# A change to a kernel

A Trainium2 kernel in raw Bass. Each change is traced through the code before it is run; then its result is given, and at the end why.

## The inputs

From the reference program:

~~~python
D_MODEL = 1024
BATCH = 1
SEQ = 256
DEPTH = 1
D_MIX = D_MODEL
CONV_CH = D_MIX // 2
CONV_WIDTH = 31
FOX_HEADS = 8
FOX_HEAD_DIM = 64
FOX_WIDTH = FOX_HEADS * FOX_HEAD_DIM
Q_BLOCK = 128
N_MEM = 256
MEM_HEADS = 4
MEM_HEAD_DIM = 128
MEM_INNER = MEM_HEADS * MEM_HEAD_DIM
D_FF = 4 * D_MODEL
EPS = 1e-6
NEG_INF = -1e30
IN_COLS = 2 * CONV_CH + 3 * FOX_WIDTH + FOX_HEADS
N_META = 16
D_MIX_2 = 2 * D_MODEL
SSD_HEAD_DIM = 64
SSD_HEADS = 24
D_SSD = SSD_HEADS * SSD_HEAD_DIM
SSD_GROUPS = 4
SSD_STATE = 128
SSD_CONV = 4
SSD_CHUNK = 128
D_XBC = D_SSD + 2 * SSD_GROUPS * SSD_STATE
D_SC = D_MIX_2 - D_SSD
SC_CONV = 3
D_IN = D_SSD + D_XBC + SSD_HEADS + 3 * D_SC
PEER_HEADS = 8
PEER_KEYS = 128
PEER_EXPERTS = PEER_KEYS * PEER_KEYS
PEER_TOPK = 16
PEER_QDIM = 256
PEER_HALF = PEER_QDIM // 2
PEER_BLOCK = 512
_drawn_inputs = setup_inputs
def setup_inputs(seed=0):
    out = dict(first_inputs(seed))
    for name, value in second_inputs(seed + 1).items():
        if name != "x":
            out[name + "_2"] = value
    return out
def setup_inputs(seed=0):
    import zlib
    import numpy as np
    out = dict(_drawn_inputs(seed))
    spreads = {}
    factors = {'conv_ln_b': 3.039, 'conv_ssd_b_2': 4.47, 'd_skip_2': 4.028, 'g_ffn_2': 3.04}
    for name, (base, spread) in spreads.items():
        noise = np.random.default_rng([zlib.crc32(name.encode()), seed]).standard_normal(out[name].shape)
        drawn = base * np.exp(spread * noise) if base else spread * noise
        out[name] = __import__('jax').numpy.asarray(drawn.astype(out[name].dtype))
    for name, factor in factors.items():
        out[name] = (out[name] * factor).astype(out[name].dtype)
    return out
~~~

## The kernel

This version passes the check below. Parts that the changes do not touch are left out, as marked.

~~~python
from contextlib import ExitStack
import numpy as np
import concourse.bass as bass
from concourse import mybir
P = 128
F32 = mybir.dt.float32
F32R = mybir.dt.float32r
U32 = mybir.dt.uint32
BF16 = mybir.dt.bfloat16
ACT = mybir.ActivationFunctionType
ALU = mybir.AluOpType
AX_X = mybir.AxisListType.X
D = 1024
KT = D // P
T = 256
TT = T // P
EPS = 1e-6
NEG = -1e30
SLOTS = 4
# ... lines 20 to 25 left out
META = 16
# ... lines 27 to 32 left out
SC_T = 4
TM = META + T
# ... lines 35 to 55 left out
COL = {}
# ... lines 57 to 81 left out
        self.eng, self.sem, self.n = eng, sem, 0
# ... lines 83 to 86 left out
    def wait(self, n=None):
        self.eng.wait_ge(self.sem, self.n if n is None else n)
def build(nc, stream, gain_cols, cols, rows, post_gains, x, mem, meta, keys_in, out, h2_spill):
    ctx = ExitStack()
    with ctx:
        def sb(name, shape, dt=F32):
            return ctx.enter_context(nc.sbuf_tensor(name, shape, dt))
        def ps(name, shape):
            return ctx.enter_context(nc.psum_tensor(name, shape, F32))
        def sem(name):
            return ctx.enter_context(nc.semaphore(name))
# ... lines 98 to 101 left out
        X = sb("X", [P, TT, D])
        xh_at = (nc.sbuf_base + 31) // 32 * 32
        xh = sb("xh", [P, KT, TM], F32R)
        xl = sb("xl", [P, KT, TM], F32R)
        ident = sb("ident", [P, P])
        masks_at = (nc.sbuf_base + 31) // 32 * 32
        upper = sb("upper", [P, P])
# ... lines 109 to 114 stand in the diff
        choice_at = (nc.sbuf_base + 31) // 32 * 32
        picks = sb("picks", [P, 3, T])
        numbers = sb("numbers", [P, KEYS])
        arena_at = (nc.sbuf_base + 31) // 32 * 32
        arena = sb("arena", [P, 32 * BLK])
        def at(name, shape, offset, dt=F32, base=None):
            return nc.alloc_sbuf_tensor_at(name, shape, dt, offset=(arena_at if base is None else base) + offset)
        colp = at("colp", [P, N_COLS], 0)
        rowp = at("rowp", [P, N_ROWS], 2304)
        rowg = at("rowg", [P, 3, D], 8768)
# ... lines 125 to 129 left out
        UP = at("UP", [P, CT, CONV_W - 1 + T], 50752)
        CV = at("CV", [P, CT, T], 55328)
        SQ = at("SQ", [P, CT, T], 59424)
        xn = at("xn", [P, 3, D], 63520)
# ... lines 134 to 146 left out
        mlp_act = at("mlp_act", [P, 2, T], 52800)
# ... lines 148 to 153 stand in the diff
        m2h = at("m2h", [P, 16, T], 40576, F32R)
        m2l = at("m2l", [P, 16, T], 56960, F32R)
        XB = at("XB", [P, XBC_T, 3 + TM], 79904)
        XS = at("XS", [P, XBC_T, TM], 102432)
        XT = at("XT", [P, 3, D_SSD], 79904)
        BN = at("BN", [P, 2, 4 * P], 98336)
        XDT = at("XDT", [P, TT, D_SSD], 40576)
        XDD = at("XDD", [P, D_SSD], 56960)
        XDM = at("XDM", [META, D_SSD], 63104)
# ... lines 163 to 190 left out
        peer_ah = at("peer_ah", [P, 2, T], 0, F32R, base=x_at)
        peer_al = at("peer_al", [P, 2, T], 2048, F32R, base=x_at)
        fin_x = at("fin_x", [P, TT, D], 0)
        fin_g = at("fin_g", [P, D], 8192)
        fin_t = at("fin_t", [P, TT, D], 12288)
        fin_j = at("fin_j", [P, TT, D], 20480)
        Y = ps("Y", [P, TT, D])
        AO = ps("AO", [P, 2, 512])
        M = ps("M", [P, 2, 512])
# ... lines 200 to 203 left out
        landed = [sem(f"landed{s}") for s in range(SLOTS)]
        split_hi, split_lo = sem("split_hi"), sem("split_lo")
        w_used = sem("w_used")
        a_free = sem("a_free")
        x_in, mem_in, par_in, row_in = [sem(f"x_in{j}") for j in range(TT)], sem("mem_in"), sem("par_in"), sem("row_in")
        gain_in, rowg_in, y_half = sem("gain_in"), sem("rowg_in"), sem("y_half")
# ... lines 210 to 212 left out
        thin_prod, thin_out = sem("thin_prod"), sem("thin_out")
# ... lines 214 to 220 stand in the diff
        conv_pad = sem("conv_pad")
# ... lines 222 to 228 left out
        post_ss, post_rstd, post_y, x_ready = sem("post_ss"), sem("post_rstd"), sem("post_y"), sem("x_ready")
# ... lines 230 to 249 left out
        ln_var, ln_rstd, fin_rstd = sem("ln_var"), sem("ln_rstd"), sem("fin_rstd")
        fin_in, fin_ss, fin_y, stored = sem("fin_in"), sem("fin_ss"), sem("fin_y"), sem("stored")
        LAST = {k: STREAM[k] + n for k, n in (("qk", 8), ("ag", 8), ("v", 4), ("mk", 4), ("mv", 4), ("wout", 8),
# ... lines 253 to 269 left out
        def down_block(b0, c, n):
# ... lines 271 to 297 stand in the diff
        groups += [("mem", h, 0) for h in range(MEM_H)]
        def members(g):
            kind, n, m = groups[g]
            if kind == "first":
# ... lines 302 to 305 left out
        def peaks(g, first, i=None):
# ... lines 307 to 365 left out
        def _(act):
            step = Steps(act, act_step)
            act.dma_start(gain[:, :], gain_cols).then_inc(gain_in, 16)
            def split(b0, j, i=0):
# ... lines 370 to 372 left out
                if not (type(i) is int and 4 * i + b < 4):
                    act.wait_ge(w_used, i * 4 + (b - 3))
# ... lines 375 to 378 left out
            def mem_scale():
                for k, (src, r, c) in enumerate(pieces()):
                    nc.scalar.activation(xn[0:r, k, :], src, ACT.Square,
                                         accum_out=stat[0:r, k:k + 1]).then_inc(norm_ss, 1)
# ... lines 383 to 386 left out
            def mem_part(k, q):
                _, r, c = pieces()[k]
                g = 2 * k + q
                act.wait_ge(norm_turned, g + 1)
                for i in range(4):
                    kt = 4 * q + i
# ... lines 393 to 414 stand in the diff
                if func is ACT.Copy and type(scale) is float and scale == 1.0:
# ... lines 416 to 428 stand in the diff
                act.wait_ge(thin_prod, i + 1)
                nc.scalar.copy(thin_t[0:width, 0:n], M[0:width, 1, 0:n]).then_inc(thin_out, 1)
# ... lines 431 to 438 left out
            for j in range(8):
# ... lines 440 to 443 left out
                if j == 2:
# ... lines 445 to 447 left out
                    nc.scalar.activation(stat[:, 32:48], stat[:, 32:48], ACT.Ln, bias=1.0).then_inc(f_ln, 1)
# ... lines 449 to 470 left out
            for s in range(8):
# ... lines 472 to 475 left out
                if s == 7:
# ... lines 477 to 481 left out
                    nc.scalar.activation(SQ[:, :, :], CV[:, :, :], ACT.Square).then_inc(ln_sq, 1)
# ... lines 483 to 489 left out
            nc.scalar.activation(UP[:, 0, 0:T], UP[:, 0, 0:T], ACT.Sqrt).then_inc(ln_rstd, 1)
            split(STREAM["wout"] + 4, 1)
            act.wait_ge(ln_y, 1)
            for c in range(CT + 1):
                if c < CT:
                    nc.scalar.activation(SQ[:, c, :], CV[:, c, :], ACT.Silu,
                                         bias=colp[:, COL["ln_b"] + c:COL["ln_b"] + c + 1],
                                         scale=colp[:, COL["ln_g"] + c:COL["ln_g"] + c + 1]).then_inc(ln_silu, 1)
                if c:
                    act.wait_ge(ln_silu, c)
                    nc.scalar.copy(mixh[:, c - 1, :], SQ[:, c - 1, :]).then_inc(ln_hi, 1)
# ... lines 501 to 521 stand in the diff
                split(STREAM["mq"] + 4, j)
                if j:
                    exponents(g0 + j - 1)
            evac("mq", 3, MQ[:, 3, :], scale=-MEM_D ** -0.5)
# ... lines 526 to 535 left out
            turned_back(g0 + 3)
# ... lines 537 to 543 stand in the diff
                def hidden(s, i):
                    b = b0 if type(i) is int and i + s == 0 else b0 + 2 * s - 1
                    act.wait_ge(w_used, i * 4 + (b + 1))
                    nc.scalar.activation(hid[:, s, :], AO[:, s, 0:T], func).then_inc(a_free, 1)
                def high(s, i):
                    act.wait_ge(hid_prod, i * 2 + (base + s + 1))
                    nc.scalar.copy(ah[:, s, :], act_[:, s, :]).then_inc(hid_hi, 1)
# ... lines 551 to 563 left out
                for s in range(2):
# ... lines 565 to 567 left out
                    high(s, i)
# ... lines 569 to 577 stand in the diff
                split(STREAM["xbc"] + 4, j)
# ... lines 579 to 581 left out
            step(nc.scalar.activation(dtz[0:META, 1, 0:24], dtz[0:META, 1, 0:24], ACT.Exp))
# ... lines 583 to 586 left out
            nc.scalar.activation(dtz[0:META, 1, 0:24], dtz[0:META, 1, 0:24], ACT.Ln, bias=1.0).then_inc(dt_ln, 1)
            nc.scalar.activation(dtz[:, 1, 24:72], dtz[:, 1, 24:72], ACT.Ln, bias=1.0).then_inc(dt_ln, 1)
# ... lines 589 to 658 left out
            for j in range(14):
                split(STREAM["wout2"] + 4, j)
                for k in range(6):
                    if TURN_AT[k] == j:
                        c, q = divmod(k, 3)
# ... lines 664 to 670 stand in the diff
                nc.scalar.copy(SCO[:, :, hs, :], M[:, hs % 2, 0:T].rearrange("p (j k) -> p j k", j=TT))\
# ... lines 672 to 678 left out
            def hidden(c, b, s, i=0):
                act.wait_ge(w_used, i * 4 + (b + 1))
# ... lines 681 to 742 left out
            def second(c, s, i, slot):
                act.wait_ge(w_used, c + (TAIL - 1 - (type(c) is int and c == 0)))
# ... lines 745 to 747 left out
            for w in range((KEYS - PAIRED) // WIN):
# ... lines 749 to 756 left out
                if ends[1]:
                    for s in range(4):
                        c = 4 * (g1 - 1) + s
# ... lines 760 to 773 stand in the diff
            def split(b0, j, i=0):
                b = b0 + j
                dve.wait_ge(split_hi, i * 4 + (b + 1))
                s = b % SLOTS
                nc.vector.tensor_tensor(wl[:, s, :], raw[:, s, :], wh[:, s, :].bitcast(F32), ALU.subtract)\
                    .then_inc(split_lo, 1)
# ... lines 780 to 782 left out
            def mem_part(k, q):
                _, r, c = pieces()[k]
                g = 2 * k + q
                dve.wait_ge(norm_hi, g + 1)
                for i in range(4):
                    kt = 4 * q + i
                    ins = nc.vector.scalar_tensor_tensor(
                        out=ml[:, kt, c:c + r], in0=M[:, g % 2, P * i:P * i + r],
# ... lines 791 to 827 stand in the diff
            dve.wait_ge(thin_hi, 1)
            nc.vector.tensor_tensor(thin_l[:, :], colp[:, COL["w_f"]:COL["w_f"] + THIN], thin_h[:, :].bitcast(F32),
                                    ALU.subtract).then_inc(thin_lo, 1)
# ... lines 831 to 836 left out
            def conv(k):
                w, c = taps[k]
                src = UP[:, c, w:w + T]
                if w == 0:
                    dve.wait_ge(conv_pad, c + 2)
                    nc.vector.tensor_scalar(CV[:, c, :], src, col("conv_w", c * CONV_W), col("conv_b", c),
                                            ALU.mult, ALU.add).then_inc(conv_step, 1)
# ... lines 844 to 931 left out
            nc.vector.scalar_tensor_tensor(out=CV[:, :, :], in0=AO[:, 0, 0:T][:, None, :].to_broadcast([P, CT, T]),
                                           scalar=-1.0 / CONV_CH, in1=CV[:, :, :], op0=ALU.mult,
                                           op1=ALU.add).then_inc(ln_xc, 1)
# ... lines 935 to 938 left out
            nc.vector.tensor_scalar(v, AO[:, 1, 0:T], 1.0 / CONV_CH, EPS, ALU.mult, ALU.add).then_inc(ln_var, 1)
# ... lines 940 to 945 left out
            for c in range(CT):
                dve.wait_ge(ln_hi, c + 1)
                nc.vector.tensor_tensor(mixl[:, c, :], SQ[:, c, :], mixh[:, c, :].bitcast(F32), ALU.subtract)\
                    .then_inc(ln_lo, 1)
# ... lines 950 to 964 stand in the diff
            g0 = FOX_GROUPS
# ... lines 966 to 971 left out
            split(STREAM["mq"] + 4, 3)
# ... lines 973 to 979 stand in the diff
            values_low(g0 + 2)
# ... lines 981 to 983 left out
            norm(3)
# ... lines 985 to 990 left out
            def mlp(name, n, hid, act_, ah, al, func, free_base, base):
# ... lines 992 to 1011 left out
                for s in range(2):
# ... lines 1013 to 1017 left out
# ... lines 1018 to 1024 stand in the diff
# ... lines 1025 to 1219 left out
            for j in range(14):
# ... lines 1221 to 1223 left out
                for k in range(6):
                    if TURN_AT[k] == j:
                        c, q = divmod(k, 3)
                        dve.wait_ge(y_hi, k + 1)
                        nc.vector.tensor_tensor(m2l[:, 4 * q:4 * q + 4, P * c:P * c + P],
# ... lines 1229 to 1240 stand in the diff
                return [(SCO[:, j, hs, :], V16[:, j, hs, :], I16[:, j, hs, :]) for j in range(TT)]
# ... lines 1242 to 1246 left out
            for j in range(17):
                hs = j - 1
                if hs >= 0:
                    dve.wait_ge(s_out, hs + 1)
                    for vals, top, pos in lists(hs):
                        first = step(nc.vector.max(top[:, 0:8], vals))
                if hs >= 1:
                    find_second(hs - 1, seen)
                if hs >= 0:
                    step.wait(first)
# ... lines 1257 to 1392 left out
            for w in range((KEYS - PAIRED) // WIN):
# ... lines 1394 to 1403 left out
                if ends[1]:
                    for s in range(4):
# ... lines 1406 to 1418 stand in the diff
            nc.gpsimd.memset(ones[:, :], 1.0).then_inc(consts, 1)
            nc.gpsimd.memset(ident[:, :], 0.0).then_inc(consts, 1)
# ... lines 1421 to 1433 left out
            def inverse_root(dst, src, n, done):
                step(nc.gpsimd.tensor_scalar(dst, src, 1.0 / n, EPS, ALU.mult, ALU.add))
# ... lines 1436 to 1452 stand in the diff
                inverse_root(stat[:, 8 + k:9 + k], stat[:, k:k + 1], D, norm_rstd)
# ... lines 1454 to 1456 left out
            for n, (j, m) in enumerate(((0, later), (1, ones), (1, later))):
                nc.gpsimd.tensor_tensor(DEC[:, :, n, :], zf[:, j, :][:, :, None].to_broadcast([P, FOX_H, P]),
                                        m[:, None, :].to_broadcast([P, FOX_H, P]), ALU.mult).then_inc(dec_done, 1)
            for p in range(3):
# ... lines 1461 to 1467 stand in the diff
                r, o, dst = (META, 96, XDM) if c == 0 else (P, 48, XDD)
                nc.gpsimd.tensor_tensor(dst[0:r, :].rearrange("p (h d) -> p h d", h=SSD_H),
# ... lines 1470 to 1509 left out
            group_norm(0)
# ... lines 1511 to 1526 stand in the diff
                return nc.tensor.matmul(o, a, b, start=start, stop=stop)
            def wide(name, j, rh, rl, n, i=0):
# ... lines 1529 to 1531 left out
                pe.wait_ge(split_lo, i * 4 + (b + 1))
                if not (type(i) is int and 4 * i + e < 2):
                    pe.wait_ge(a_free, i * 4 + (e - 1))
                wide_products(s, e % 2, rh, rl, n).then_inc(w_used, 1)
# ... lines 1536 to 1544 left out
            def flat(s, outs, ah, al, offs, first, last):
                for j in range(len(outs)):
                    for n, o in enumerate(offs):
                        mm(outs[j][n], ah[j], wh[:, s, o:o + 512], first, False)
                        mm(outs[j][n], ah[j], wl[:, s, o:o + 512], False, False)
                        ins = mm(outs[j][n], al[j], wh[:, s, o:o + 512], False, last)
                return ins
            Y4 = [[Y[:, j, 0:512], Y[:, j, 512:1024]] for j in range(TT)]
            def flat_stage(name, kts, ah, al, ready):
                for i, kt in enumerate(kts[:-2]):
# ... lines 1555 to 1557 left out
                    flat(b % SLOTS, Y4, [ah[:, kt, P * j:P * j + P] for j in range(TT)],
                         [al[:, kt, P * j:P * j + P] for j in range(TT)], (0, 512), i == 0, False)\
                        .then_inc(w_used, 1)
                m = len(kts) - 2
                last_two(name, lambda i: ah[:, kts[m + i], :], lambda i: al[:, kts[m + i], :], lambda i: ready(m + i))
            def half_block(b0, half, ah, al, c0, k):
                pe.wait_ge(split_lo, b0 + k + 1)
                for q in range(2):
                    kt = 2 * k + q
# ... lines 1567 to 1570 left out
                ins.then_inc(w_used, 1)
            def mem_part(k, q):
                _, r, _ = pieces()[k]
# ... lines 1574 to 1577 left out
                for i in range(4):
                    kt = 4 * q + i
# ... lines 1580 to 1604 stand in the diff
                    ins = mm(o, l, xh[:, kt, 0:cols], False, kt == KT - 1)
# ... lines 1606 to 1623 stand in the diff
                    e = slice(at + width * kt, at + width * kt + width)
                    mm(o, thin_h[:, e], xh[:, kt, 0:n], kt == 0, False)
                    mm(o, thin_l[:, e], xh[:, kt, 0:n], False, False)
                    ins = mm(o, thin_h[:, e], xl[:, kt, 0:n], False, kt == KT - 1)
# ... lines 1628 to 1747 left out
            def mlp(name, n, ah, al, base):
                b0 = STREAM[name]
                def up(s, i, bank):
                    b = b0 + 2 * s - 1
                    pe.wait_ge(split_lo, i * 4 + (b + 1))
                    pe.wait_ge(a_free, i * 2 + (A_BASE[name] + s - 1))
                    wide_products(b % SLOTS, bank, xh, xl, T).then_inc(w_used, 1)
                def down(b, s, i, first, last):
                    pe.wait_ge(split_lo, i * 4 + (b + 1))
                    pe.wait_ge(hid_lo, i * 2 + (base + s + 1))
                    flat(b % SLOTS, Y4, [ah[:, s, P * j:P * j + P] for j in range(TT)],
                         [al[:, s, P * j:P * j + P] for j in range(TT)], (0, 512), first, last).then_inc(w_used, 1)
# ... lines 1760 to 1763 left out
                with pe.Fori(1, n // 2 - 1) as i:
                    for s in range(2):
                        up(s + 1, i, (s + 1) % 2)
# ... lines 1767 to 1773 stand in the diff
            pe.wait_ge(a_free, A_BASE["xbc"])
            norm(4)
            first_wide(4, TM)
            wide("xbc", 1, xh, xl, TM)
# ... lines 1778 to 1788 left out
            a1, a2, a0 = dtz[:, 3, 24:48], dtz[:, 3, 48:72], dtz[0:META, 3, 0:24]
            mm(M[:, 1, 0:24], upper[:, :], a1, True, True)
            mm(M[:, 1, 24:48], upper[:, :], a2, True, True)
            mm(M[:, 1, 48:72], later[:, :], a1, True, True)
# ... lines 1793 to 1799 stand in the diff
                if n >= len(turned):
                    return
                _, r, t0, q = turned[n]
# ... lines 1803 to 1815 left out
            def sc_wide(n):
                b = STREAM["sc"] + n
                pe.wait_ge(split_lo, b + 1)
# ... lines 1819 to 1978 left out
            def down(n, b, s, i, first, last):
                pe.wait_ge(split_lo, i * 4 + (b + 1))
                pe.wait_ge(hid_lo, n + (FF_CHUNKS + 1))
                flat(b % SLOTS, Y4, [peer_ah[:, s, P * j:P * j + P] for j in range(TT)],
                     [peer_al[:, s, P * j:P * j + P] for j in range(TT)], (0, 512), first, last).then_inc(w_used, 1)
# ... lines 1984 to 1994 left out
                    down(i * 4 + (PAIRED + s), TAIL + s, s % 2, i, False, False)
# ... lines 1996 to 2008 stand in the diff
    from concourse.bass_utils import run_bass_kernel_spmd as _run
    a = {k: np.asarray(v) for k, v in inputs.items()}
    def wide_blocks(w):
        return w.reshape(KT, P, -1, P).transpose(2, 1, 0, 3).reshape(-1, P, BLK)
# ... lines 2013 to 2067 left out
~~~

## The check

Each version is built for the chip and then run in the instruction-level simulator with its race detector on. The run must end, and the outputs must be finite and agree with the reference within bounds. A version can fail by a data race, a semaphore race, a deadlock, NaN or inf, wrong values, a read of memory that it has not written, or a refusal by the build. The simulator fills memory that was never written with NaN and refuses most reads of bytes that still belong to an earlier tile. The race detector takes semaphore waits and drains, with what follows from them, as order. Queue order serves between TensorE's matmuls and transposes, except in the row-tile case below; on another engine it does not order a compute instruction's write after an earlier compute instruction's read, whatever the distance. It also counts as data races, when nothing orders them, two engines on one PSUM bank and 32-partition quadrant, reads included; two matmuls from different row tiles of one tiling mode into one bank and quadrant; and two Pool instructions in which different Q7 cores both read or both write the same 16 partitions, the cores being counted from each operand's start partition. A wait on an engine's compute instruction covers its earlier compute instructions. Most reads of SBUF or PSUM bytes last written under another tensor's name are refused, padding included.

## Change 1, to the kernel above

~~~diff
--- before.py
+++ after.py
@@ -109,6 +109,7 @@
         later = sb("later", [P, P])
         ones = sb("ones", [P, P])
         neg_half = sb("neg_half", [P, 1])
+        eps = sb("eps", [P, 1])
         ranks = sb("ranks", [P, 2, TOPK], BF16)
         gain = sb("gain", [P, GAINS * KT])
         stat = sb("stat", [P, 48])
@@ -148,6 +149,7 @@
         mlp_ah = at("mlp_ah", [P, 2, T], 54848, F32R)
         mlp_al = at("mlp_al", [P, 2, T], 56896, F32R)
         metax = at("metax", [META, D], 126976)
+        junk = at("junk", [P, D], 75808)
         SCX = at("SCX", [P, 3 * SC_T, TM], 8768)
         SP = at("SP", [P, SC_T, 2 + TM], 21824)
         Z = at("Z", [P, TT, D_SSD], 28288)
@@ -214,7 +216,12 @@
         vec_step, act_step, pool_step = sem("vec_step"), sem("act_step"), sem("pool_step")
         norm_ss, norm_rstd, norm_scaled = sem("norm_ss"), sem("norm_rstd"), sem("norm_scaled")
         norm_turned, norm_hi, norm_lo = sem("norm_turned"), sem("norm_hi"), sem("norm_lo")
-        tile_ss, tile_rstd, tile_scaled = sem("tile_ss"), sem("tile_rstd"), sem("tile_scaled")
+        eps_in, half_rows = sem("eps_in"), sem("half_rows")
+        tile_ss, tile_eps, tile_root = sem("tile_ss"), sem("tile_eps"), sem("tile_root")
+        tile_rstd, tile_scaled = sem("tile_rstd"), sem("tile_scaled")
+        meta_ss, meta_rstd, meta_scaled = sem("meta_ss"), sem("meta_rstd"), sem("meta_scaled")
+        meta_turned, meta_hi, meta_lo = sem("meta_turned"), sem("meta_hi"), sem("meta_lo")
+        post_eps, post_root, fin_eps, fin_root = (sem(n) for n in ("post_eps", "post_root", "fin_eps", "fin_root"))
         tile_turned, tile_hi, tile_lo = sem("tile_turned"), sem("tile_hi"), sem("tile_lo")
         first_rows = sem("first_rows")
         v_out, f_prod, mv_out = sem("v_out"), sem("f_prod"), sem("mv_out")
@@ -271,27 +278,18 @@
             return b0 + 2 * c + 2 if c < n - 1 else b0 + 2 * n - 1
         def pieces():
             return [(memx[:, j, :], P, j * P) for j in range(TT)]
-        TILES = {0: (0, 1), 2: (0, 1), 3: (0, 1), 4: (2, 0, 1), 5: (0, 1)}
-        TILE_BASE = {}
-        n_tiles = 0
-        for n in (0, 2, 3, 4, 5):
-            TILE_BASE[n] = n_tiles
-            n_tiles += len(TILES[n])
-        SCALED = {}
-        for n, k in ((0, 0), (0, 1), (2, 0), (2, 1), (4, 2), (3, 0), (3, 1), (4, 0), (4, 1), (5, 0), (5, 1)):
-            SCALED[n, k] = len(SCALED) + 1
+        NORMS = (0, 2, 3, 4, 5)
+        HALVES = (slice(0, D // 2), slice(D // 2, D))
         FIRST = {0: "ag", 2: "mq", 3: "mlp", 4: "xbc", 5: "wq"}
         STAGE_BEFORE = {2: "wout", 3: "mo", 4: "mlp", 5: "wout2"}
-        def tile(n, k):
-            if k == 2:
-                return metax[:, :], META, 0
-            return X[:, k, :], P, P * k + (META if n == 4 else 0)
-        def turn_bank(n, i, k):
-            if k == 2:
-                return M[:, i // 4, P * (i % 4):P * (i % 4) + P]
+        def turn_bank(n, i):
             e = A_BASE[FIRST[n]] % 2
             return [AO[:, e, :], AO[:, 1 - e, :], M[:, 0, :], M[:, 1, :], Y[:, 0, 0:512], Y[:, 0, 512:],
-                    Y[:, 1, 0:512], Y[:, 1, 512:]][i][:, 0:P]
+                    Y[:, 1, 0:512], Y[:, 1, 512:]][i]
+        def meta_bank(i):
+            return M[:, i // 4, P * (i % 4):P * (i % 4) + META]
+        def token_cols(n):
+            return slice(META, META + T) if n == 4 else slice(0, T)
         groups = [("first", 0, 0), ("second", 0, 0), ("second", 0, 1),
                   ("first", 1, 0), ("second", 1, 0), ("second", 1, 1)]
         FOX_GROUPS = len(groups)
@@ -393,22 +391,39 @@
                     ins = nc.scalar.activation(mh[:, kt, c:c + r], M[:, g % 2, P * i:P * i + r], ACT.Copy,
                                                scale=gain[:, KT + kt:KT + kt + 1])
                 ins.then_inc(norm_hi, 1)
-            def tile_square(n, k):
-                src, r, _ = tile(n, k)
-                nc.scalar.activation(xn[0:r, k, :], src, ACT.Square,
-                                     accum_out=stat[0:r, k:k + 1]).then_inc(tile_ss, 1)
-            def tile_high(n, k):
-                _, r, c = tile(n, k)
+            def tile_squares(n, ready):
+                q = NORMS.index(n)
+                ready(0)
+                nc.scalar.activation(junk[:, :], X[:, 0, :], ACT.Square, scale=D ** -0.5,
+                                     accum_out=stat[:, 0:1]).then_inc(tile_ss, 1)
+                act.wait_ge(tile_ss, 3 * q + 1)
+                nc.scalar.activation(stat[:, 8:9], stat[:, 0:1], ACT.Sqrt, bias=eps[:, :]).then_inc(tile_root, 1)
+                for m, h in enumerate(HALVES):
+                    ready(1 + m)
+                    nc.scalar.activation(junk[:, h], X[:, 1, h], ACT.Square, scale=D ** -0.5,
+                                         accum_out=stat[:, 1 + 2 * m:2 + 2 * m]).then_inc(tile_ss, 1)
+                act.wait_ge(tile_ss, 3 * q + 3)
+                act.wait_ge(tile_eps, q + 1)
+                nc.scalar.activation(stat[:, 9:10], stat[:, 3:4], ACT.Sqrt, bias=stat[:, 11:12]).then_inc(tile_root, 1)
+            def tile_high(n):
                 for i in range(KT):
-                    act.wait_ge(tile_turned, KT * (TILE_BASE[n] + TILES[n].index(k)) + (KT if k == 2 else i + 1))
-                    nc.scalar.activation(xh[:, i, c:c + r], turn_bank(n, i, k)[:, 0:r], ACT.Copy,
+                    act.wait_ge(tile_turned, KT * NORMS.index(n) + i + 1)
+                    nc.scalar.activation(xh[:, i, token_cols(n)], turn_bank(n, i)[:, 0:T], ACT.Copy,
                                          scale=gain[:, n * KT + i:n * KT + i + 1]).then_inc(tile_hi, 1)
             def norm(n, ready):
-                for k in range(TT):
-                    ready(k)
-                    tile_square(n, k)
-                for k in range(TT):
-                    tile_high(n, k)
+                tile_squares(n, ready)
+                tile_high(n)
+            def meta_square():
+                nc.scalar.activation(xn[0:META, 2, :], metax[:, :], ACT.Square,
+                                     accum_out=stat[0:META, 2:3]).then_inc(meta_ss, 1)
+            def meta_high():
+                act.wait_ge(meta_turned, 1)
+                for i in range(KT):
+                    ins = nc.scalar.activation(xh[:, i, 0:META], meta_bank(i), ACT.Copy,
+                                               scale=gain[:, 4 * KT + i:4 * KT + i + 1])
+                ins.then_inc(meta_hi, 1)
+            def root_table():
+                nc.scalar.activation(stat[:, 15:16], eps[:, :], ACT.Sqrt)
             def evac(name, j, dest, n=T, scale=1.0, i=0, func=ACT.Copy):
                 e = A_BASE[name] + j
                 act.wait_ge(w_used, i * 4 + (STREAM[name] + j + 1))
@@ -416,13 +431,12 @@
                     nc.scalar.copy(dest, AO[:, e % 2, 0:n]).then_inc(a_free, 1)
                 else:
                     nc.scalar.activation(dest, AO[:, e % 2, 0:n], func, scale=scale).then_inc(a_free, 1)
-            for k in range(TT):
-                act.wait_ge(x_in[k], 16)
-                tile_square(0, k)
+            act.wait_ge(eps_in, 1)
+            root_table()
+            tile_squares(0, lambda m: act.wait_ge(x_in[min(m, 1)], 16))
             act.wait_ge(gain_in, 16)
             split(0, 0)
-            tile_high(0, 0)
-            tile_high(0, 1)
+            tile_high(0)
             for j in range(1, SLOTS):
                 split(0, j)
             def thin_copy(i, width, n):
@@ -501,21 +515,30 @@
             for j in range(2, 6):
                 split(STREAM["wout"] + 4, j)
             def post(p):
-                for j in range(TT):
-                    if j == 0:
-                        act.wait_ge(first_rows, p + 1)
+                root_table()
+                act.wait_ge(first_rows, p + 1)
+                nc.scalar.activation(junk[:, :], Y[:, 0, :], ACT.Square, scale=D ** -0.5,
+                                     accum_out=stat[:, 4:5]).then_inc(post_ss, 1)
+                act.wait_ge(post_ss, 3 * p + 1)
+                nc.scalar.activation(stat[:, 12:13], stat[:, 4:5], ACT.Sqrt, bias=eps[:, :]).then_inc(post_root, 1)
+                for m, h in enumerate(HALVES):
+                    if m == 0:
+                        act.wait_ge(half_rows, p + 1)
                     else:
                         act.wait_ge(w_used, LAST[STAGE_BEFORE[p + 2]])
-                    nc.scalar.activation(xn[:, j, :], Y[:, j, :], ACT.Square,
-                                         accum_out=stat[:, 4 + j:5 + j]).then_inc(post_ss, 1)
+                    nc.scalar.activation(junk[:, h], Y[:, 1, h], ACT.Square, scale=D ** -0.5,
+                                         accum_out=stat[:, 5 + m:6 + m]).then_inc(post_ss, 1)
+                act.wait_ge(post_ss, 3 * p + 3)
+                act.wait_ge(post_eps, p + 1)
+                nc.scalar.activation(stat[:, 13:14], stat[:, 6:7], ACT.Sqrt, bias=stat[:, 7:8]).then_inc(post_root, 1)
             def held_back(name):
                 for b in (LAST[name] - 2, LAST[name] - 1):
                     split(b + 4, 0)
             post(0)
-            norm(2, lambda k: act.wait_ge(x_ready, k + 1))
+            norm(2, lambda m: act.wait_ge(x_ready, 0 + m + 1))
             held_back("wout")
             act.wait_ge(meta_in, 16)
-            tile_square(4, 2)
+            meta_square()
             g0 = FOX_GROUPS
             for j in range(3):
                 evac("mq", j, MQ[:, j, :], scale=-MEM_D ** -0.5)
@@ -537,7 +560,7 @@
             values_high(g0 + 3)
             split(STREAM["mo"] + 4, 1)
             post(1)
-            norm(3, lambda k: act.wait_ge(x_ready, 2 + k + 1))
+            norm(3, lambda m: act.wait_ge(x_ready, 3 + m + 1))
             held_back("mo")
             def mlp(name, n, hid, act_, ah, func, base):
                 b0 = STREAM[name]
@@ -569,9 +592,9 @@
                     if s == 0:
                         split(b0 + 2 * c + 4, 0)
             mlp("mlp", FF_CHUNKS, mlp_hid, mlp_act, mlp_ah, ACT.Copy, 0)
-            tile_high(4, 2)
+            meta_high()
             post(2)
-            norm(4, lambda k: act.wait_ge(x_ready, 4 + k + 1))
+            norm(4, lambda m: act.wait_ge(x_ready, 6 + m + 1))
             held_back("mlp")
             for j in range(4):
                 evac("xbc", j, XB[:, j, 3:], TM)
@@ -664,7 +687,8 @@
                         act.wait_ge(y_turn, k + 1)
                         nc.scalar.copy(m2h[:, 4 * q:4 * q + 4, P * c:P * c + P],
                                        M[:, k % 2, :].rearrange("p (k t) -> p k t", k=4)).then_inc(y_hi, 1)
-            norm(5, lambda k: act.wait_ge(x_ready, 6 + k + 1))
+            root_table()
+            norm(5, lambda m: act.wait_ge(x_ready, 9 + m + 1))
             held_back("wout2")
             def score_out(hs):
                 act.wait_ge(s_prod, hs + 1)
@@ -760,14 +784,25 @@
                         second(c, s, g1 - 1, c + PAIRED - AHEAD)
                 if w + PAIRED // WIN + 2 < WINDOWS:
                     gates_in(w + PAIRED // WIN + 2)
-            for j in range(TT):
-                act.wait_ge(fin_y, j + 1)
-                nc.scalar.activation(fin_j[:, j, :], fin_t[:, j, :], ACT.Square,
-                                     accum_out=stat[:, 4 + j:5 + j]).then_inc(fin_ss, 1)
-            for j in range(TT):
-                act.wait_ge(fin_y, 2 + j + 1)
-                act.dma_start(out[:, j, :], fin_x[:, j, :]).then_inc(stored, 16)
-            act.wait_ge(stored, 32)
+            root_table()
+            act.wait_ge(fin_y, 1)
+            nc.scalar.activation(fin_j[:, 0, :], fin_t[:, 0, :], ACT.Square, scale=D ** -0.5,
+                                 accum_out=stat[:, 4:5]).then_inc(fin_ss, 1)
+            act.wait_ge(fin_ss, 1)
+            nc.scalar.activation(stat[:, 12:13], stat[:, 4:5], ACT.Sqrt, bias=eps[:, :]).then_inc(fin_root, 1)
+            for m, h in enumerate(HALVES):
+                act.wait_ge(fin_y, 2 + m)
+                nc.scalar.activation(fin_j[:, 1, h], fin_t[:, 1, h], ACT.Square, scale=D ** -0.5,
+                                     accum_out=stat[:, 5 + m:6 + m]).then_inc(fin_ss, 1)
+            act.wait_ge(fin_ss, 3)
+            act.wait_ge(fin_eps, 1)
+            nc.scalar.activation(stat[:, 13:14], stat[:, 6:7], ACT.Sqrt, bias=stat[:, 7:8]).then_inc(fin_root, 1)
+            act.wait_ge(fin_y, 4)
+            act.dma_start(out[:, 0, :], fin_x[:, 0, :]).then_inc(stored, 16)
+            for m, h in enumerate(HALVES):
+                act.wait_ge(fin_y, 5 + m)
+                act.dma_start(out[:, 1, h], fin_x[:, 1, h]).then_inc(stored, 16)
+            act.wait_ge(stored, 48)
         @block.vector
         def _(dve):
             step = Steps(dve, vec_step)
@@ -791,37 +826,50 @@
                         scalar=gain[:, KT + kt:KT + kt + 1],
                         in1=mh[:, kt, c:c + r].bitcast(F32), op0=ALU.mult, op1=ALU.subtract)
                 ins.then_inc(norm_lo, 1)
+            def inverse(c, done):
+                return nc.vector.reciprocal(stat[:, c:c + 1], stat[:, c:c + 1]).then_inc(done, 1)
             def tile_scale(n, k):
-                src, r, _ = tile(n, k)
-                dve.wait_ge(tile_rstd, SCALED[n, k])
-                nc.vector.tensor_scalar(xn[0:r, k, :], src, stat[0:r, 8 + k:9 + k], None, ALU.mult)\
-                    .then_inc(tile_scaled, 1)
-            def tile_low(n, k, first=0, last=KT):
-                _, r, c = tile(n, k)
-                for i in range(first, last):
-                    dve.wait_ge(tile_hi, KT * (TILE_BASE[n] + TILES[n].index(k)) + (KT if k == 2 else i + 1))
+                q = NORMS.index(n)
+                dve.wait_ge(tile_root, 2 * q + k + 1)
+                inverse(8 + k, tile_rstd)
+                dve.wait_ge(tile_rstd, 2 * q + k + 1)
+                for h in HALVES if k else (slice(0, D),):
+                    nc.vector.tensor_scalar(xn[:, k, h], X[:, k, h], stat[:, 8 + k:9 + k], None, ALU.mult)\
+                        .then_inc(tile_scaled, 1)
+            def tile_low(n):
+                for i in range(KT):
+                    dve.wait_ge(tile_hi, KT * NORMS.index(n) + i + 1)
                     nc.vector.scalar_tensor_tensor(
-                        out=xl[:, i, c:c + r], in0=turn_bank(n, i, k)[:, 0:r],
+                        out=xl[:, i, token_cols(n)], in0=turn_bank(n, i)[:, 0:T],
                         scalar=gain[:, n * KT + i:n * KT + i + 1],
-                        in1=xh[:, i, c:c + r].bitcast(F32), op0=ALU.mult, op1=ALU.subtract).then_inc(tile_lo, 1)
+                        in1=xh[:, i, token_cols(n)].bitcast(F32), op0=ALU.mult, op1=ALU.subtract).then_inc(tile_lo, 1)
             def norm(n):
                 tile_scale(n, 0)
-                tile_low(n, 0, 0, 2)
                 tile_scale(n, 1)
-                tile_low(n, 0, 2, KT)
-                tile_low(n, 1)
+                tile_low(n)
+            def meta_scale():
+                dve.wait_ge(meta_rstd, 1)
+                nc.vector.tensor_scalar(xn[0:META, 2, :], metax[:, :], stat[0:META, 10:11], None, ALU.mult)\
+                    .then_inc(meta_scaled, 1)
+            def meta_low():
+                dve.wait_ge(meta_hi, 1)
+                for i in range(KT):
+                    ins = nc.vector.scalar_tensor_tensor(
+                        out=xl[:, i, 0:META], in0=meta_bank(i), scalar=gain[:, 4 * KT + i:4 * KT + i + 1],
+                        in1=xh[:, i, 0:META].bitcast(F32), op0=ALU.mult, op1=ALU.subtract)
+                ins.then_inc(meta_lo, 1)
             def held_back(name):
                 for b in (LAST[name] - 2, LAST[name] - 1):
                     split(b + 4, 0)
             def col(name, k):
                 return colp[:, COL[name] + k:COL[name] + k + 1]
+            nc.vector.memset(eps[:, :], EPS).then_inc(eps_in, 1)
             nc.vector.memset(UP[:, :, 0:CONV_W - 1], 0.0).then_inc(conv_pad, 1)
             dve.wait_ge(gain_in, 16)
             tile_scale(0, 0)
             tile_scale(0, 1)
             split(0, 0)
-            tile_low(0, 0)
-            tile_low(0, 1)
+            tile_low(0)
             for j in range(1, SLOTS):
                 split(0, j)
             dve.wait_ge(par_in, 16)
@@ -950,15 +998,30 @@
             for j in range(2, 6):
                 split(STREAM["wout"] + 4, j)
             def post(p):
+                def weighed_rows(k, h):
+                    nc.vector.tensor_tensor(xn[:, k, h], Y[:, k, h], rowg[:, p, h], ALU.mult).then_inc(post_y, 1)
+                def add_rows(k, h):
+                    nc.vector.scalar_tensor_tensor(out=X[:, k, h], in0=xn[:, k, h], scalar=stat[:, 12 + k:13 + k],
+                                                   in1=X[:, k, h], op0=ALU.mult, op1=ALU.add).then_inc(x_ready, 1)
                 if p == 0:
                     dve.wait_ge(rowg_in, 48)
-                for j in range(TT):
-                    dve.wait_ge(post_rstd, 2 * p + j + 1)
-                    nc.vector.scalar_tensor_tensor(out=xn[:, j, :], in0=Y[:, j, :], scalar=stat[:, 12 + j:13 + j],
-                                                   in1=rowg[:, p, :], op0=ALU.mult, op1=ALU.mult)\
-                        .then_inc(post_y, 1)
-                    dve.wait_ge(post_y, 2 * p + j + 1)
-                    nc.vector.tensor_tensor(X[:, j, :], X[:, j, :], xn[:, j, :], ALU.add).then_inc(x_ready, 1)
+                dve.wait_ge(first_rows, p + 1)
+                weighed_rows(0, slice(0, D))
+                dve.wait_ge(post_root, 2 * p + 1)
+                inverse(12, post_rstd)
+                dve.wait_ge(post_rstd, 2 * p + 1)
+                dve.wait_ge(post_y, 3 * p + 1)
+                add_rows(0, slice(0, D))
+                dve.wait_ge(half_rows, p + 1)
+                weighed_rows(1, HALVES[0])
+                dve.wait_ge(w_used, LAST[STAGE_BEFORE[p + 2]])
+                weighed_rows(1, HALVES[1])
+                dve.wait_ge(post_root, 2 * p + 2)
+                inverse(13, post_rstd)
+                dve.wait_ge(post_rstd, 2 * p + 2)
+                dve.wait_ge(post_y, 3 * p + 3)
+                for h in HALVES:
+                    add_rows(1, h)
             post(0)
             norm(2)
             held_back("wout")
@@ -973,7 +1036,7 @@
             peak(g0 + 3)
             probabilities(g0 + 2)
             values_low(g0)
-            tile_scale(4, 2)
+            meta_scale()
             values_low(g0 + 1)
             probabilities(g0 + 3)
             split(STREAM["mo"] + 4, 0)
@@ -1018,7 +1081,7 @@
                     if s == 0:
                         split(down_block(b0, c - 1, n) + 4, 0)
             mlp("mlp", FF_CHUNKS, mlp_hid, mlp_act, mlp_ah, mlp_al, squared_relu, A_BASE["mlp"], 0)
-            tile_low(4, 2)
+            meta_low()
             post(2)
             norm(4)
             held_back("mlp")
@@ -1229,12 +1292,14 @@
                                                 M[:, k % 2, :].rearrange("p (k t) -> p k t", k=4),
                                                 m2h[:, 4 * q:4 * q + 4, P * c:P * c + P].bitcast(F32),
                                                 ALU.subtract).then_inc(y_lo, 1)
-            for j in range(TT):
-                if j == 0:
-                    dve.wait_ge(first_rows, 4)
+            dve.wait_ge(first_rows, 4)
+            nc.vector.tensor_tensor(X[:, 0, :], X[:, 0, :], Y[:, 0, :], ALU.add).then_inc(x_ready, 1)
+            for m, h in enumerate(HALVES):
+                if m == 0:
+                    dve.wait_ge(half_rows, 4)
                 else:
                     dve.wait_ge(w_used, LAST["wout2"])
-                nc.vector.tensor_tensor(X[:, j, :], X[:, j, :], Y[:, j, :], ALU.add).then_inc(x_ready, 1)
+                nc.vector.tensor_tensor(X[:, 1, h], X[:, 1, h], Y[:, 1, h], ALU.add).then_inc(x_ready, 1)
             norm(5)
             held_back("wout2")
             def lists(hs):
@@ -1406,13 +1471,19 @@
                         c = 4 * (g1 - 1) + s
                         second(c, s, g1 - 1, c + PAIRED - AHEAD, v)
             dve.wait_ge(fin_in, 32)
-            for j in range(TT):
-                dve.wait_ge(y_half, j + 1)
-                nc.vector.tensor_tensor(fin_t[:, j, :], fin_x[:, j, :], Y[:, j, :], ALU.add).then_inc(fin_y, 1)
-            for j in range(TT):
-                dve.wait_ge(fin_rstd, j + 1)
-                nc.vector.scalar_tensor_tensor(out=fin_x[:, j, :], in0=fin_t[:, j, :], scalar=stat[:, 12 + j:13 + j],
-                                               in1=fin_g[:, :], op0=ALU.mult, op1=ALU.mult).then_inc(fin_y, 1)
+            dve.wait_ge(y_half, 1)
+            nc.vector.tensor_tensor(fin_t[:, 0, :], fin_x[:, 0, :], Y[:, 0, :], ALU.add).then_inc(fin_y, 1)
+            for m, h in enumerate(HALVES):
+                dve.wait_ge(y_half, 2 + m)
+                nc.vector.tensor_tensor(fin_t[:, 1, h], fin_x[:, 1, h], Y[:, 1, h], ALU.add).then_inc(fin_y, 1)
+            for k in range(TT):
+                dve.wait_ge(fin_root, k + 1)
+                inverse(12 + k, fin_rstd)
+                dve.wait_ge(fin_rstd, k + 1)
+                for h in HALVES if k else (slice(0, D),):
+                    nc.vector.scalar_tensor_tensor(out=fin_x[:, k, h], in0=fin_t[:, k, h],
+                                                   scalar=stat[:, 12 + k:13 + k], in1=fin_g[:, h],
+                                                   op0=ALU.mult, op1=ALU.mult).then_inc(fin_y, 1)
         @block.gpsimd
         def _(pool):
             step = Steps(pool, pool_step)
@@ -1436,17 +1507,14 @@
                 step.wait()
                 nc.gpsimd.tensor_tensor(dst, dst, neg_half[0:dst.shape[0], :].to_broadcast(list(dst.shape)), ALU.pow)\
                     .then_inc(done, 1)
-            def tile_root(n, k):
-                _, r, _ = tile(n, k)
-                pool.wait_ge(tile_ss, SCALED[n, k])
-                inverse_root(stat[0:r, 8 + k:9 + k], stat[0:r, k:k + 1], D, tile_rstd)
+            def with_eps(dst, src, done):
+                nc.gpsimd.tensor_scalar(stat[:, dst:dst + 1], stat[:, src:src + 1], EPS, None, ALU.add).then_inc(done, 1)
             def norm(n):
-                for k in range(TT):
-                    tile_root(n, k)
+                pool.wait_ge(tile_ss, 3 * NORMS.index(n) + 2)
+                with_eps(11, 1, tile_eps)
             def post(p):
-                for j in range(TT):
-                    pool.wait_ge(post_ss, 2 * p + j + 1)
-                    inverse_root(stat[:, 12 + j:13 + j], stat[:, 4 + j:5 + j], D, post_rstd)
+                pool.wait_ge(post_ss, 3 * p + 2)
+                with_eps(7, 5, post_eps)
             norm(0)
             for k in range(TT):
                 pool.wait_ge(norm_ss, k + 1)
@@ -1461,7 +1529,8 @@
                 post(p)
                 norm(2 + p)
                 if p == 0:
-                    tile_root(4, 2)
+                    pool.wait_ge(meta_ss, 1)
+                    inverse_root(stat[0:META, 10:11], stat[0:META, 2:3], D, meta_rstd)
             def bc(t, r, w=SSD_D):
                 return t[:, :, None].to_broadcast([r, SSD_H, w])
             def spread_xdd(c):
@@ -1511,16 +1580,15 @@
             group_norm(1)
             pool.wait_ge(w_used, LAST["wout2"])
             pool.dma_start(keys[:, :, :], keys_in).then_inc(keys_land, 16)
-            pool.wait_ge(x_ready, 8)
+            pool.wait_ge(x_ready, 12)
             pool.dma_start(h2_spill, X[:, :, :]).then_inc(spilled, 16)
             norm(5)
             pool.wait_ge(spilled, 16)
-            pool.wait_ge(tile_scaled, n_tiles)
+            pool.wait_ge(tile_scaled, 3 * len(NORMS))
             nc.gpsimd.iota(numbers[:, :], [[1, KEYS]], base=0, channel_multiplier=0,
                            allow_small_or_imprecise_dtypes=True).then_inc(numbered, 1)
-            for j in range(TT):
-                pool.wait_ge(fin_ss, j + 1)
-                inverse_root(stat[:, 12 + j:13 + j], stat[:, 4 + j:5 + j], D, fin_rstd)
+            pool.wait_ge(fin_ss, 2)
+            with_eps(7, 5, fin_eps)
         @block.tensor
         def _(pe):
             def mm(o, a, b, start, stop):
@@ -1580,25 +1648,28 @@
                     ins = nc.tensor.transpose(M[:, g % 2, P * i:P * i + r], xn[0:r, k, P * kt:P * kt + P],
                                               ident[0:r, 0:r])
                 ins.then_inc(norm_turned, 1)
-            def tile_turn(n, k):
-                _, r, _ = tile(n, k)
-                t = TILE_BASE[n] + TILES[n].index(k)
-                pe.wait_ge(tile_scaled, SCALED[n, k])
+            def norm(n):
+                q = NORMS.index(n)
+                for k in range(TT):
+                    for i in range(KT):
+                        if i % (KT // 2) == 0:
+                            pe.wait_ge(tile_scaled, 3 * q + 1 + (0 if k == 0 else 1 + 2 * i // KT))
+                        ins = nc.tensor.transpose(turn_bank(n, i)[:, P * k:P * k + P], xn[:, k, P * i:P * i + P],
+                                                  ident[:, :])
+                        if k:
+                            ins.then_inc(tile_turned, 1)
+            def meta_turn():
+                pe.wait_ge(meta_scaled, 1)
                 for i in range(KT):
-                    if k == 1 or (n == 4 and k == 0):
-                        pe.wait_ge(tile_lo, KT * (t - 1) + (i + 1 if k == 1 else KT))
-                    nc.tensor.transpose(turn_bank(n, i, k)[:, 0:r], xn[0:r, k, P * i:P * i + P],
-                                        ident[0:r, 0:r]).then_inc(tile_turned, 1)
-            def norm(n):
-                tile_turn(n, 0)
-                tile_turn(n, 1)
+                    ins = nc.tensor.transpose(meta_bank(i), xn[0:META, 2, P * i:P * i + P], ident[0:META, 0:META])
+                ins.then_inc(meta_turned, 1)
             def first_wide(n, cols):
                 name = FIRST[n]
                 s, e = STREAM[name] % SLOTS, A_BASE[name] % 2
                 pe.wait_ge(split_lo, STREAM[name] + 1)
                 o = AO[:, e, 0:cols]
                 for kt in range(KT):
-                    pe.wait_ge(tile_lo, KT * (TILE_BASE[n] + len(TILES[n]) - 1) + kt + 1)
+                    pe.wait_ge(tile_lo, KT * NORMS.index(n) + kt + 1)
                     h, l = wh[:, s, P * kt:P * kt + P], wl[:, s, P * kt:P * kt + P]
                     mm(o, h, xh[:, kt, 0:cols], kt == 0, False)
                     mm(o, h, xl[:, kt, 0:cols], False, False)
@@ -1606,18 +1677,20 @@
                 ins.then_inc(w_used, 1)
             def last_two(name, ah, al, ready=None):
                 blocks = (LAST[name] - 2, LAST[name] - 1)
-                for j in range(TT):
+                for n, b in enumerate(blocks):
+                    pe.wait_ge(split_lo, b + 1)
+                    if ready:
+                        ready(n)
+                    ins = flat(b % SLOTS, [Y4[0]], [ah(n)[:, 0:P]], [al(n)[:, 0:P]], (0, 512), False, n == 1)
+                ins.then_inc(first_rows, 1)
+                for half in range(2):
                     for n, b in enumerate(blocks):
-                        if j == 0:
-                            pe.wait_ge(split_lo, b + 1)
-                            if ready:
-                                ready(n)
-                        ins = flat(b % SLOTS, [Y4[j]], [ah(n)[:, P * j:P * j + P]], [al(n)[:, P * j:P * j + P]],
-                                   (0, 512), False, n == 1)
-                        if j == 1:
+                        ins = flat(b % SLOTS, [[Y4[1][half]]], [ah(n)[:, P:2 * P]], [al(n)[:, P:2 * P]], (512 * half,),
+                                   False, n == 1)
+                        if half:
                             ins.then_inc(w_used, 1)
-                    if j == 0:
-                        ins.then_inc(first_rows, 1)
+                    if half == 0:
+                        ins.then_inc(half_rows, 1)
             def thin(at, width, n):
                 o = M[0:width, 1, 0:n]
                 for kt in range(KT):
@@ -1767,7 +1840,7 @@
                         down(b0 + 2 + 2 * s, s, i, False, False)
                 i = n // 2 - 1
                 up(1, i, 1)
-                tile_turn(4, 2)
+                meta_turn()
                 last_two(name, lambda k: ah[:, k, :], lambda k: al[:, k, :],
                          lambda k: pe.wait_ge(hid_lo, base + n - 1 + k))
             mlp("mlp", FF_CHUNKS, mlp_ah, mlp_al, 0)
@@ -1793,7 +1866,7 @@
             mm(M[:, 1, 72:96], ones[:, :], a1, True, True)
             mm(M[0:META, 1, 96:120], later[0:META, 0:META], a0, True, True).then_inc(ac_prod, 1)
             xbc_groups(3, XBC_T // 4)
-            pe.wait_ge(x_ready, 6)
+            pe.wait_ge(x_ready, 9)
             pe.wait_ge(ac_exp, 2)
             turned = turned_tiles()
             def turn(n):
@@ -1996,13 +2069,13 @@
             i = (KEYS - PAIRED) // 4 - 1
             for s in range(2):
                 down(KEYS - 4 + s, TAIL + s, s, i, False, False)
-            for j in range(TT):
+            for j, halves in ((0, (0, 1)), (1, (0,)), (1, (1,))):
                 for s in range(2):
                     b = N_BLOCKS - 2 + s
                     pe.wait_ge(split_lo, b + 1)
                     pe.wait_ge(hid_lo, KEYS - 1 + s + FF_CHUNKS)
-                    ins = flat(b % SLOTS, [Y4[j]], [peer_ah[:, s, P * j:P * j + P]],
-                               [peer_al[:, s, P * j:P * j + P]], (0, 512), False, s == 1)
+                    ins = flat(b % SLOTS, [[Y4[j][h] for h in halves]], [peer_ah[:, s, P * j:P * j + P]],
+                               [peer_al[:, s, P * j:P * j + P]], [512 * h for h in halves], False, s == 1)
                 ins.then_inc(y_half, 1)
 def kernel(**inputs):
     import concourse.bacc as _bacc
~~~

### Trace

1. The diff hunk by hunk.
 - `eps` [P,1] joins SBUF. `junk` [P,D] sits at 75808, covering 75808 to 79904.
 - New semaphores: `eps_in`, `half_rows`, `tile_eps`, `tile_root`, the `meta_*` set, `post_eps`, `post_root`, `fin_eps`, `fin_root`.
 - `TILES`, `SCALED` and `tile` give way to `NORMS`, `HALVES`, `meta_bank` and `token_cols`; `turn_bank` now returns whole banks.
 - ACT: `tile_squares`, `tile_high`, `meta_*`, `root_table`, and a new start, `post` and tail.
 - DVE: `inverse`, `tile_scale`, `tile_low`, `meta_*`, the `eps` memset, `post`, the residual before norm 5, and the tail.
 - Pool: `with_eps` replaces most inverse roots, and the counts become 12 and `3 * len(NORMS)`.
 - PE: `norm` puts both row tiles into one bank; `meta_turn`, `last_two` in three parts, and a tail in three parts.

2. Space and names. `xn` ends at 63520 + 12288 = 75808, where `junk` starts; `junk` ends at 79904, where `XB` and `XT` start. `m2l` ends at 56960 + 16384 = 73344. Other arena tensors (lines 125 to 129, 134 to 146 and 163 to 190) are left out, so any further overlap with `junk` cannot be decided here. `junk` is only written, never read. `eps` is written by the DVE `memset`, and ACT's first use follows `act.wait_ge(eps_in, 1)`.

3. Norm 0, q = 0. ACT squares `X[:, 0, :]` after `x_in[0]`, giving `tile_ss` 1, then waits for 1 and takes the root of `stat[:, 0:1]`: `tile_root` 1. The halves of row tile 1 give `tile_ss` 2 and 3, into columns 1 and 3. Pool waits for 2, adds EPS to column 1 into column 11, and gives `tile_eps` 1. ACT waits for `tile_ss` 3 and `tile_eps` 1, and its root of column 3 plus column 11 is sqrt(mean + EPS). The scale `D ** -0.5` is squared to 1/D, so the value is right. For the last norm, q = 4, the waits are 13, 14 and 15 and the roots are 9 and 10, which match DVE's `2 * q + k + 1`.
 Are the writes of `junk` ordered against one another? The full write is followed by the wait on `tile_ss` `3 * q + 1`, and the two half writes are disjoint.

4. DVE scaling. `inverse(8 + k, tile_rstd)` works in place, and the scalar use waits for `tile_rstd` `2 * q + k + 1`. That closes the hazard in which a statistic is read stale by the next vector instruction. `tile_scaled` rises by 1 + 2 = 3 per norm, so `3 * len(NORMS)` = 15 is the reachable total.

5. PE `norm`. For k = 0, i = 0 and i = 4 wait for `3q + 1`. For k = 1, i = 0 waits for `3q + 2` and i = 4 for `3q + 3`. Each bank gets columns 0 to 127 and then 128 to 255, and only the second transpose raises `tile_turned`, by 8 per norm. ACT waits for `8q + i + 1` before reading bank i, and DVE reads it after `tile_hi`. PE is then in another bank, and queue order serves between its own writes.
 Could the k = 0 transposes into Y banks meet DVE or ACT still reading Y? `tile_scale` stands after all of DVE's `post`, and `post` has waited for `post_root` `2 * p + 2`, which follows ACT's reads. That is closed.

6. Meta. `meta_square` gives `meta_ss`, Pool forms column 10, DVE scales, PE transposes into `M`, ACT reads, and DVE reads after `meta_hi`. PE's norm 4 writes `M` again only after a `tile_scaled` that DVE raises after `meta_low`; a wait on that engine's instruction covers its earlier ones. `meta_lo` has no printed wait, but the `tile_lo` wait in `first_wide(4, TM)` covers that write.

7. `last_two`. The first part raises `first_rows` after both blocks finish `Y[:, 0]`. The half 0 part finishes `Y[:, 1, 0:512]` and raises `half_rows`. The half 1 part raises `w_used` twice, as before. The `split_lo` waits stay in the first loop, and PE is in order after them. Each half is its own 2 KiB bank, so an early reader of half 0 does not meet PE in half 1.

8. `post(0)` on ACT:
 `act.wait_ge(first_rows, p + 1)`
 `nc.scalar.activation(junk[:, :], Y[:, 0, :], ACT.Square, ...)`.
 With p = 0 this starts at `first_rows` 1 and reads Y's first two banks on all 128 partitions. DVE's `post(0)` runs:
 `dve.wait_ge(first_rows, p + 1)`
 `weighed_rows(0, slice(0, D))`,
 which is `tensor_tensor(xn[:, k, h], Y[:, k, h], rowg[:, p, h], ALU.mult)` on the same `Y[:, 0, :]`.
 Does any wait order these two reads? The earlier DVE code waited on `post_rstd` first, and that came from Pool after ACT's `post_ss`, so ACT's read was over. The new DVE code waits on `post_root` only after `weighed_rows(0)`. Ahead of it stand `rowg_in` 48, which is a load, and `first_rows`, which is PE's. On ACT's side nothing waits on `post_y`; its waits are `first_rows`, `post_ss`, `half_rows`, `w_used` and `post_eps`. So neither read follows the other by a semaphore.
 The Trainium skill's page on PSUM counts two engines in one bank and quadrant at once as a collision, reads against reads included, with wrong data for the readers. The check counts the same as a data race.

9. Is the second row tile ordered any better? ACT reads `Y[:, 1, 0:512]` after `half_rows` 1, and DVE's `weighed_rows(1, HALVES[0])` waits for the same `half_rows` 1. DVE by then holds `post_root` 1, which covers only ACT's first square and root. Half 1 waits on the same `w_used` count on both engines. These are two more unordered pairs, and p = 1 and 2 repeat all three.

10. Remaining places. Before norm 5 only DVE reads Y: `X[:, 0, :]`, then two halves, so `x_ready` reaches 9 + 3 = 12, as Pool waits for. ACT's norms wait from bases 0, 3, 6 and 9, and PE waits for 9 before the next stage, so the counts agree. In the tail only DVE reads Y; `y_half` reaches 3 and `fin_y` goes 1, 2, 3, then 4, 5, 6, with the stores after each; `stored` 48 is three DMAs of 16. No wait is left short on the printed lines.
 The new operands look legal: `weighed_rows` has one PSUM input and two SBUF tensors, and Pool's `with_eps` touches SBUF only.

11. Weighing. The statistics, counts and bank reuse hold, and no cycle shows. The overlap of `junk` with unseen tensors stays open but is not needed. The unordered ACT and DVE reads of Y in `post(0)` are certain from the printed waits and come before any wrong output could be compared. The forecast is a data race: a PSUM bank conflict between the Square on ACT and `weighed_rows` on DVE.

Verdict before the run: it fails with a data race (chance of passing: 3 in 100).

### Result

The version failed with a data race.

~~~text
PsumBankConflict: PSUM bank conflict (core 0): Activation READ(Y) and the earlier DVE READ(Y) both use PSUM bank 0, partitions 0-31, and nothing orders them: the earlier instruction is DVE instruction #236 and engine Activation is only synchronized with DVE instructions through #233.
Prior Instruction I-3171 : DVE TensorTensor wait:S[first_rows]>=1 out=[dt.float32@xn_60_set:[[3072, 128], [1, 1024]]] in=[dt.float32@Y_set:[[2048, 128], [1, 1024]], dt.float32@rowg_51_set:[[3072, 128], [1, 1024]]] op=AluOpType.mult  update:S[post_y]++1
Current Instruction I-654 : ACT Activation wait:S[first_rows]>=1 out=[dt.float32@junk_78_set:[[1024, 128], [1, 1024]], dt.float32@stat_set+4:[[48, 128], [1, 1]]] in=[dt.float32@Y_set:[[2048, 128], [1, 1024]], 0, 0.03125, 0] func=ActivationFunctionType.Square  update:S[post_ss]++1
~~~

## Trying a fix

Steps 8 and 9 found it: Activation I-654 and DVE I-3171 both wait only for `first_rows` 1, and both read bank 0 of `Y`. DVE must wait for `post_ss` counts `3 * p + 1`, `+ 2` and `+ 3` before its three `weighed_rows`.

~~~diff
--- before.py
+++ after.py
@@ -1007,4 +1007,5 @@
                     dve.wait_ge(rowg_in, 48)
                 dve.wait_ge(first_rows, p + 1)
+                dve.wait_ge(post_ss, 3 * p + 1)
                 weighed_rows(0, slice(0, D))
                 dve.wait_ge(post_root, 2 * p + 1)
@@ -1014,6 +1015,8 @@
                 add_rows(0, slice(0, D))
                 dve.wait_ge(half_rows, p + 1)
+                dve.wait_ge(post_ss, 3 * p + 2)
                 weighed_rows(1, HALVES[0])
                 dve.wait_ge(w_used, LAST[STAGE_BEFORE[p + 2]])
+                dve.wait_ge(post_ss, 3 * p + 3)
                 weighed_rows(1, HALVES[1])
                 dve.wait_ge(post_root, 2 * p + 2)
~~~

Each DVE read of `Y` now follows the ACT `Square` on the same banks, for p = 0, 1 and 2. ACT raises `post_ss` three times per post without waiting for DVE inside it, so the counts are reachable and no cycle arises. No counter total changes. The remaining risk is a second fault behind the first, likely in the overlap of `junk` with tensors whose lines are left out. A pass is the likelier outcome. Chance of passing: 84 in 100.

The patched version passed the check.

The run confirms that no pair of ACT and DVE reads of `Y` in one bank and quadrant is left unordered in `post`; the patched version was not run on a chip. The patch cures the fault: each `weighed_rows` now follows the Square on its banks. It gives up the overlap of the two engines on the same banks, while ACT may still square row tile 1 as DVE weighs row tile 0. The three waits were tested together, so none is proven alone.

## Why change 1 failed

The deciding rule, that two engines in one bank and quadrant collide even when both read, comes from the Trainium skill's PSUM page and from the check's own list of data races.

Before the change, DVE waited for `post_rstd` ahead of its read, and Pool raised that only after ACT's square had ended.

On a chip the fault is real when the two reads meet in one bank and quadrant at once: that page measured ScalarE reads against VectorE reads raising the collision error, with mostly wrong data.

The trace in hindsight. Step 8 decided it, by setting the waits ahead of both reads side by side and finding only PE's `first_rows` in common. Step 9's two further pairs, on the halves of row tile 1, were not reached by the failing run; the patched version closes them with its last two waits. Step 2 left open an overlap of `junk` with tensors in left-out lines; the patched version leaves `junk` where it was and passed the check. The counts of steps 3, 4, 5 and 10 recount correctly: 15 for `tile_scaled`, 12 for `x_ready`, 48 for `stored`.

To carry over. When a change lets a second engine start on PSUM data without waiting for the first reader's result, check that some semaphore still orders the two engines' reads wherever they share a bank and a 32-partition quadrant. A shared wait on the producer orders neither reader after the other.
